# A change to a kernel

A Trainium2 kernel in Tile for eight cores. Each change is traced through the code before it is run; then its result is given, and at the end why.

## The inputs

From the reference program:

~~~python
D_MODEL = 1024
BATCH = 1
SEQ = 512
DEPTH = 1
PLE_DIM = 256
D_FF = 2816
GM_HEADS = 4
GM_HEAD_DIM = 128
GM_WIDTH = GM_HEADS * GM_HEAD_DIM
GM_CHUNK = 128
DN_HEADS = 4
DN_HEAD_DIM = 128
DN_WIDTH = DN_HEADS * DN_HEAD_DIM
DN_CHUNK = 64
N_DIR = 2
CONV_WIDTH = 5
MIX_WIDTH = GM_WIDTH + DN_WIDTH
EPS = 1e-6
SPLITS = (GM_WIDTH, 2 * GM_WIDTH, 2 * GM_WIDTH + 3 * DN_WIDTH, 2 * GM_WIDTH + 4 * DN_WIDTH,
          2 * GM_WIDTH + 4 * DN_WIDTH + N_DIR * DN_HEADS)
IN_COLS = 2 * GM_WIDTH + 4 * DN_WIDTH + 2 * N_DIR * DN_HEADS
kernel_name = 'hybrid_gmlp_gdn_macaron_encoder'
_drawn_inputs = setup_float32
def setup_float32(seed: int = 0) -> dict:
    key = jax.random.key(0)
    ks = jax.random.split(key, 32)
    f32 = jnp.float32
    L = DEPTH
    def nrm(i, shape, scale):
        return jax.random.normal(ks[i], shape, f32) * scale
    def gain(i, shape):
        return 1.0 + nrm(i, shape, 0.05)
    x = nrm(0, (BATCH, SEQ, D_MODEL), 1.0)
    p = nrm(1, (DEPTH, BATCH, SEQ, PLE_DIM), 1.0)
    a_log = jnp.log(jax.random.uniform(ks[13], (L, N_DIR, DN_HEADS), f32, 1.0, 16.0))
    dt = jnp.exp(jax.random.uniform(ks[14], (L, N_DIR, DN_HEADS), f32, math.log(1e-3), math.log(1e-1)))
    dt_bias = dt + jnp.log(-jnp.expm1(-dt))
    return {
        'x': x,
        'p': p,
        'ffn1_norm': gain(2, (L, D_MODEL)),
        'ffn1_w_gate': nrm(3, (L, D_MODEL, D_FF), D_MODEL ** -0.5),
        'ffn1_w_up': nrm(4, (L, D_MODEL, D_FF), D_MODEL ** -0.5),
        'ffn1_w_down': nrm(5, (L, D_FF, D_MODEL), D_FF ** -0.5),
        'mix_norm': gain(6, (L, D_MODEL)),
        'w_in': nrm(7, (L, D_MODEL, IN_COLS), D_MODEL ** -0.5),
        'gm_ln_g': gain(8, (L, GM_HEADS, GM_HEAD_DIM)),
        'gm_ln_b': nrm(9, (L, GM_HEADS, GM_HEAD_DIM), 0.02),
        'gm_ws': nrm(10, (L, GM_HEADS, GM_CHUNK, GM_CHUNK), GM_CHUNK ** -0.5),
        'gm_bs': 1.0 + nrm(11, (L, GM_HEADS, GM_CHUNK), 0.1),
        'dn_conv_w': nrm(12, (L, CONV_WIDTH, 3 * DN_WIDTH), CONV_WIDTH ** -0.5),
        'dn_a_log': a_log,
        'dn_dt_bias': dt_bias,
        'dn_out_norm': gain(15, (L, DN_HEAD_DIM)),
        'w_out': nrm(16, (L, MIX_WIDTH, D_MODEL), MIX_WIDTH ** -0.5),
        'ffn2_norm': gain(17, (L, D_MODEL)),
        'ffn2_w_gate': nrm(18, (L, D_MODEL, D_FF), D_MODEL ** -0.5),
        'ffn2_w_up': nrm(19, (L, D_MODEL, D_FF), D_MODEL ** -0.5),
        'ffn2_w_down': nrm(20, (L, D_FF, D_MODEL), D_FF ** -0.5),
        'ple_proj': nrm(21, (L, PLE_DIM, D_MODEL), PLE_DIM ** -0.5),
        'ple_norm': gain(22, (L, D_MODEL)),
        'ple_gate_norm': gain(23, (L, D_MODEL)),
        'ple_gate_w': nrm(24, (L, D_MODEL, D_MODEL), D_MODEL ** -0.5),
        'ple_gate_b': nrm(25, (L, D_MODEL), 0.02),
        'final_norm': gain(26, (D_MODEL,)),
    }
def setup_float32(seed=0):
    import zlib
    import numpy as np
    out = dict(_drawn_inputs(seed))
    spreads = {}
    factors = {'gm_ln_g': 3.47,
     'gm_ln_b': 8.0,
     'dn_out_norm': 3.674,
     'ffn2_norm': 3.811,
     'ple_norm': 10.168,
     'ple_gate_norm': 25.493,
     'ple_gate_b': 60.864}
    for name, (base, spread) in spreads.items():
        noise = np.random.default_rng([zlib.crc32(name.encode()), seed]).standard_normal(out[name].shape)
        drawn = base * np.exp(spread * noise) if base else spread * noise
        out[name] = __import__('jax').numpy.asarray(drawn.astype(out[name].dtype))
    for name, factor in factors.items():
        out[name] = (out[name] * factor).astype(out[name].dtype)
    return out
def setup_inputs():
    return {k: jnp.asarray(v).astype(jnp.bfloat16) for k, v in setup_float32(0).items()}
~~~

## The kernel

This version passes the check below. Parts that the changes do not touch are left out, as marked.

~~~python
import ml_dtypes
import numpy as np
import concourse.bass as bass
from concourse import mybir
AF = mybir.ActivationFunctionType
OP = mybir.AluOpType
BF = mybir.dt.bfloat16
F32 = mybir.dt.float32
I32 = mybir.dt.int32
GROUPS = [list(range(8))]
EPS = 1e-6
RB_MAGIC = 1597463007.0
def input_shard_spec():
    head = ("core_a", "core_b")
    every = ("core_a", "core_b", "hbm")
    return {
        "x": (None, every, None),
        "p": (None, None, every, None),
        "ffn1_w_gate": (None, None, every),
        "ffn1_w_up": (None, None, every),
        "ffn1_w_down": (None, every, None),
        "ffn2_w_gate": (None, None, every),
# ... lines 23 to 29 left out
def _tables():
# ... lines 31 to 34 left out
        before = (i[:, None] <= i[None, :]) if d == 0 else (i[:, None] >= i[None, :])
        strict = before & (i[:, None] != i[None, :])
        slots = [np.where(before, 0.0, -1e30), np.where(strict, 0.0, -1e30)]
        for hf in range(2):
            slots.append(before[hf * 64 + p64, :].astype(np.float64))
        for hf in range(2):
# ... lines 41 to 48 left out
        def compact(m):
            return np.concatenate([m[0:64, 0:64], m[64:128, 64:128]], axis=0)
# ... lines 51 to 59 left out
    bf = ml_dtypes.bfloat16
    return (np.stack(bts).astype(bf), np.stack(fts).astype(np.float32),
            np.eye(128).astype(bf), np.concatenate([np.eye(128, dtype=np.float32), sel], axis=1))
def kernel(tc, ins, outs):
    nc = tc.nc
    pid = nc.partition_id()
    head = pid // 2
    dirn = pid % 2
    tb_np, tf_np, id_np, cf_np = _tables()
    NB = tb_np.shape[2]
# ... lines 70 to 73 left out
    def after(dep, on):
        tc.add_manual_dep(
            dep.ins, on.ins.name,
            mybir.DependencyInfo(mybir.DependencyClass.Sync, mybir.DependencyReason.DATA),
            reason="order",
        )
    with tc.sbuf_pool(name="sb", bufs=1) as pool, tc.psum_pool(name="ps", bufs=8) as pp:
        cur = [pool]
        def T(name, shape, dt=BF, tag=None, bufs=None, pl=None):
            kw = {}
            if tag:
                kw = dict(tag=tag, bufs=bufs or 1)
            return (pl or cur[-1]).tile(shape, dt, name=name, **kw)
        def open_pool(name):
            cm = tc.tile_pool(name=name, bufs=1, reuse_waits="tile")
            cur.append(cm.__enter__())
            return cm
        def close_pool(cm):
            cur.pop()
            cm.__exit__(None, None, None)
        def PS(name, dt=F32):
            return pp.tile([128, 512 if dt == F32 else 1024], dt, name=name, tag="bank")
        V, S, G, PE, SY = nc.vector, nc.scalar, nc.gpsimd, nc.tensor, nc.sync
        every0 = [T(f"every0_{i}", [128, 8, 4, 64]) for i in range(2)]
        every1 = [T(f"every1_{i}", [128, 8, 4, 64]) for i in range(2)]
        every2 = every0
        gall = T("gall", [128, 8, 1, 16])
        frall = T("frall", [128, 8, 1, 1], F32)
        PIECES = ((0, 4), (4, 2), (6, 2))
        rs1 = [T(f"rs1_{i}", [128, 8, n, 64]) for i, (_, n) in enumerate(PIECES)]
        rs2 = rs1
        yrecv = T("yrecv", [128, 8, 2, 64])
        shared = [*[t[:] for t in every0], *[t[:] for t in every1], gall[:], frall[:], yrecv[:], *[t[:] for t in rs1]]
        with tc.collective(replica_groups=GROUPS, shared_outs=shared, sems=17) as cc, \
                tc.manual_schedule(engines={mybir.EngineType.Activation, mybir.EngineType.PE, mybir.EngineType.DVE, mybir.EngineType.Pool}):
            sem = iter(cc.sems)
            def gather(out, inp):
                s = next(sem)
                inc = cc.remote_dma_broadcast_einops(out, inp, remote_sem=s, repeat="R p a b -> S p R a b")
                cc.wait_inc(s, inc, acquire=[out])
            def alltoall(out, inp):
                s = next(sem)
                inc = cc.remote_dma_broadcast_einops(out, inp, remote_sem=s, rearrange="R p S a b -> S p R a b")
                cc.wait_inc(s, inc, acquire=[out])
            xown = T("xown", [64, 1024])
            SY.dma_start(out=xown[:], in_=ins["x"][0])
# ... lines 120 to 125 left out
            p1pool = cur[-1]
            w1g, w1u, w1d = T("w1g", [128, 8, 352]), T("w1u", [128, 8, 352]), T("w1d", [128, 3, 1024])
            cur.append(pool)
            SY.dma_start(out=w1g[:], in_=ins["ffn1_w_gate"][0].rearrange("(k p) c -> p k c", p=128))
            w1u_src = ins["ffn1_w_up"][0].rearrange("(k p) c -> p k c", p=128)
            SY.dma_start(out=w1u[:, 0:4, :], in_=w1u_src[:, 0:4, :])
            def load_ffn(g_, u_, d_, which):
                r = []
                if g_ is not None:
                    r.append(SY.dma_start(out=g_[:], in_=ins[f"ffn{which}_w_gate"][0].rearrange("(k p) c -> p k c", p=128)))
                if which == 1:
                    r.append(SY.dma_start(out=u_[:, 4:8, :], in_=w1u_src[:, 4:8, :]))
                else:
                    r.append(SY.dma_start(out=u_[:], in_=ins[f"ffn{which}_w_up"][0].rearrange("(k p) c -> p k c", p=128)))
                wd = ins[f"ffn{which}_w_down"][0]
                r.append(SY.dma_start(out=d_[:, 0:2, :], in_=wd[0:256, :].rearrange("(k p) c -> p k c", p=128)))
                r.append(SY.dma_start(out=d_[0:96, 2, :], in_=wd[256:352, :]))
                return r
            ones = T("ones", [128, 128])
            V.memset(ones[:], 1.0)
# ... lines 146 to 155 left out
            LNEXP, EXPTANH, SILU, GELU = "natural_log_exp_and_others", "exp_and_others", "silu_and_others", "gelu_apprx_tanh_and_others"
            table = S.preload_act_table_set
            def newton(v, n, name, iters=2):
# ... lines 159 to 164 left out
                for it in range(iters):
                    t = T(f"{name}_t{it}", [128, n], F32)
                    yn = T(f"{name}_y{it + 1}", [128, n], F32)
                    if n == 1:
                        V.tensor_scalar(t[:], y, y, hv[:], OP.mult, OP.mult)
                        V.tensor_scalar(yn[:], t[:], 1.5, y, OP.add, OP.mult)
                    else:
                        V.tensor_tensor(t[:], y, y, OP.mult)
                        V.scalar_tensor_tensor(t[:], t[:], -0.5, v, OP.mult, OP.mult)
                        V.scalar_tensor_tensor(yn[:], t[:], 1.5, y, OP.add, OP.mult)
                    y = yn[:]
                return y
            def rsqrt_act(src, n, scale, name):
                l = T(name + "_l", [128, n], F32)
                S.activation(l[:], src, AF.Ln, bias=epst[:], scale=scale)
                y = T(name + "_y", [128, n], F32)
                S.activation(y[:], l[:], AF.Exp, scale=-0.5)
                return y[:]
            def norm_T(parts, gcol, tag, out, before=None, wait=None, dest=None, hooks=(None, None)):
                sq = T("sq" + tag, [128, 8, 64])
                hg = T("hg" + tag, [128, 8, 64], F32)
                pn = PS("pn" + tag)
                def sums(d0, n):
                    for k in range(d0, d0 + n):
                        PE.matmul(pn[:, 0:64], ones[:], sq[:, k, :], start=k == 0, stop=k == 7)
                for i, (hp, d0, n) in enumerate(parts):
                    if before:
                        before(i)
                    if i == 1:
                        sums(*parts[0][1:])
                        if before:
                            before(2)
                    S.activation(sq[:, d0:d0 + n, :].rearrange("p k t -> p (k t)"), hp, AF.Square)
                    V.tensor_tensor(hg[:, d0:d0 + n, :], hp.rearrange("p (k t) -> p k t", k=n),
                                    gcol[:, d0:d0 + n].unsqueeze(2).to_broadcast([128, n, 64]), OP.mult)
                    if i == 0 and hooks[0]:
                        hooks[0]()
                sums(*parts[1][1:])
                if wait:
                    wait()
                y = rsqrt_act(pn[:, 0:64], 64, 1.0 / 1024, "nn" + tag)
                if hooks[1]:
                    hooks[1]()
                G.tensor_tensor(out[:, 6:8, :], hg[:, 6:8, :], y.unsqueeze(1).to_broadcast([128, 2, 64]), OP.mult)
                r = V.tensor_tensor(out[:, 0:4, :], hg[:, 0:4, :], y.unsqueeze(1).to_broadcast([128, 4, 64]), OP.mult)
                if dest:
                    gather(dest[0][:], out[:, 0:4, :])
                V.tensor_tensor(out[:, 4:6, :], hg[:, 4:6, :], y.unsqueeze(1).to_broadcast([128, 2, 64]), OP.mult)
                if dest:
                    gather(dest[1][:], out[:, 4:8, :])
                return r
            def warm(rhs, n, tag):
                pwm = PS("warm" + tag)
                for i in range(n):
                    PE.matmul(pwm[:, 0:rhs.shape[-1]], ones[:], rhs, start=True, stop=True)
            def hilo(parts, tag):
                hi, lo = T("hi" + tag, [128, 512]), T("lo" + tag, [128, 512])
                for hp, d0, n in parts:
                    cs = slice(d0 * 64, (d0 + n) * 64)
                    S.activation(hi[:, cs], hp, AF.Copy)
                    V.tensor_tensor(lo[:, cs], hp, hi[:, cs], OP.subtract)
                return hi, lo
            table(LNEXP)
            warm(ones[:], 20, "i")
# ... lines 229 to 235 left out
            n0 = T("n0", [128, 8, 64])
            n0op = norm_T([(px[0][:, 0:256], 0, 4), (px[1][:, 0:256], 4, 4)], col0[:], "x", n0, dest=every0, wait=lambda: warm(ones[:], 12, "j"))
            table(SILU)
            for dm in load_ffn(None, w1u, w1d, 1):
                after(dm, n0op)
            cols_r = T("cols_r", [40, 128])
# ... lines 242 to 245 left out
            for i in range(3):
                SY.dma_start(out=cols_r[25 + 5 * i:30 + 5 * i, :], in_=ins["dn_conv_w"][0, :, bass.ds(head * 128 + 512 * i, 128)])
            sc = T("sc", [128, 16])
            SY.dma_start(out=sc[:, 0:8], in_=ins["dn_a_log"][:, :, :].rearrange("o a b -> o (a b)").partition_broadcast(128).rearrange("p o d -> p (o d)"))
# ... lines 250 to 279 left out
            idc = T("idc", [128, 4, 64])
            def setup1(part):
                if part == 1:
                    for j in range(7, 15):
                        V.tensor_scalar(diag[:, j, :], ident, colv[:, 25 + j:26 + j], None, OP.mult)
                    return
                pc = PS("pc", BF)
                PE.transpose(pc[:, 0:40], cols_r[:], ident[0:40, 0:40])
                V.tensor_copy(colv[:], pc[:, 0:40])
                G.tensor_copy(idq[:], ident.unsqueeze(1).to_broadcast([128, 4, 128]))
                for hf in range(2):
                    hs = slice(hf * 64, (hf + 1) * 64)
                    G.tensor_copy(idc[hs, :, :], ident[hs, hs].unsqueeze(1).to_broadcast([64, 4, 64]))
                for j in range(7):
                    V.tensor_scalar(diag[:, j, :], ident, colv[:, 25 + j:26 + j], None, OP.mult)
# ... lines 295 to 299 left out
                V.tensor_scalar(hout[:], outn, 0.5, None, OP.mult)
            hout = T("hout", [128, 1], F32)
            FFW = ((0, 128), (128, 128), (256, 96))
            def merge_tail(wg, wu, eng, tag, pl):
                wm = T("wm" + tag, [128, 8, 192], pl=pl)
                for o, w_, a, n in ((0, wg, 256, 64), (128, wg, 320, 32), (64, wu, 256, 64), (160, wu, 320, 32)):
                    eng.tensor_copy(wm[:, :, o:o + n], w_[:, :, a:a + n])
                return wm
            def ffn(mov, wg, wu, wd, wm, dests, tag, mid=None):
                hT = T("hT" + tag, [128, 3, 512])
                SG = lambda i: T(f"sg{tag}{i}", [128, 512], F32, tag="sg", bufs=3, pl=pool)
                pgs = [PS(f"pg{tag}{f}") for f in range(2)]
                for kh in range(2):
                    for f in range(2):
                        for k in range(4 * kh, 4 * kh + 4):
                            PE.matmul(pgs[f][:], wg[:, k, f * 128:(f + 1) * 128], mov(k, 0, 8), start=k == 0, stop=k == 7)
                sgs = [SG(0), SG(1)]
                for f in range(2):
                    S.activation(sgs[f][:], pgs[f][:], AF.Silu)
                pA, pB, sA = PS("pA" + tag), PS("pB" + tag), SG(2)
                for k in range(8):
                    PE.matmul(pA[:], wm[:, k, 0:128], mov(k, 0, 8), start=k == 0, stop=k == 7)
                S.activation(sA[64:128, :], pA[0:64, :], AF.Silu)
                V.tensor_tensor(hT[0:64, 2, :], sA[64:128, :], pA[64:128, :], OP.mult)
                for k in range(8):
                    for hf in range(2):
                        PE.matmul(pB[hf * 64:(hf + 1) * 64, 0:256], wm[:, k, 128:192], mov(k, 4 * hf, 4 * hf + 4), start=k == 0, stop=k == 7)
# ... lines 327 to 332 left out
                for f in range(2):
# ... lines 334 to 336 left out
                    V.tensor_tensor(hT[:, f, :], sgs[f][:], pu[:], OP.mult)
                    if mid and f == 0:
                        mid(1)
                snds = [T(f"snd{tag}{piece}", [128, 8, n, 64], tag=f"snd{piece}", pl=pool) for piece, (_, n) in enumerate(PIECES)]
                pds = {}
                def down(dk, fs):
                    if dk not in pds:
                        pds[dk] = PS(f"pd{tag}{dk}")
                    if dk == 7:
                        pds[8] = PS(f"pd{tag}8")
                        for hf in range(2):
                            for f in fs:
                                m = FFW[f][1]
                                PE.matmul(pds[7 + hf][:, 0:256], wd[0:m, f, dk * 128:(dk + 1) * 128], hT[0:m, f, hf * 256:(hf + 1) * 256], start=f == 0, stop=f == 1)
                        return
                    for f in fs:
                        m = FFW[f][1]
                        PE.matmul(pds[dk][:], wd[0:m, f, dk * 128:(dk + 1) * 128], hT[0:m, f, :], start=f == 0, stop=f == 1)
                for dk in range(3):
                    down(dk, (0, 2))
                for piece, (d0, n) in enumerate(PIECES):
                    for q in range(n):
                        dk = d0 + q
                        down(dk, (1,) if dk < 3 else (0, 2, 1))
                        if dk == 7:
                            ev = S.activation(snds[piece][:, 0:4, q, :], pds[7][:, 0:256].rearrange("p (s t) -> p s t", s=4), AF.Copy)
                            V.tensor_copy(snds[piece][:, 4:8, q, :], pds[8][:, 0:256].rearrange("p (s t) -> p s t", s=4))
                            continue
                        src = pds[dk][:].rearrange("p (s t) -> p s t", s=8)
                        if q % 2:
                            ev = S.activation(snds[piece][:, :, q, :], src, AF.Copy)
                        else:
                            V.tensor_copy(snds[piece][:, :, q, :], src)
                    alltoall(dests[piece][:], snds[piece][:])
                return ev
            def reduce_piece(recv, prs, piece):
                d0, n = PIECES[piece]
                pr, o = prs[d0 // 4], (d0 % 4) * 64
                for r in range(8):
                    PE.matmul(pr[:, o:o + n * 64], halfid[:], recv[piece][:, r, :, :].rearrange("p a b -> p (a b)"),
                              start=False, stop=r == 7, skip_group_check=True)
            def reduce_norm(recv, prs, gcol, tag, out, wait, dest, hooks=(None, None)):
                parts = [(prs[0][:, 0:256], 0, 4), (prs[1][:, 0:256], 4, 4)]
                r = norm_T(parts, gcol, tag, out, lambda i: reduce_piece(recv, prs, i),
                           wait, dest, hooks)
                return parts, r
            cur.pop()
            wm1 = merge_tail(w1g, w1u, V, "1", p1pool)
            lastev = ffn(lambda k, a, b: every0[k // 4][:, a:b, k % 4, :], w1g, w1u, w1d, wm1, rs1, "a", setup1)
            close_pool(p1)
            plate = open_pool("plate")
            w2g, w2u, w2d = T("w2g", [128, 8, 352]), T("w2u", [128, 8, 352]), T("w2d", [128, 3, 1024])
            wout, plew, gw = T("wout", [128, 8, 1024]), T("plew", [128, 2, 1024]), T("gw", [128, 8, 1024])
            plen, fin = T("plen", [128, 512]), T("fin", [128, 512])
            gb_r = T("gb_r", [1, 1024])
            cur.append(pool)
            mids = []
            for j, off in ((3, 512), (4, 0)):
                mids.append(SY.dma_start(out=wz[:, j, :, :], in_=wi[:, :, bass.ds(head * 128 + off, 128)]))
            for dm in mids:
                after(dm, lastev)
            pr1 = [PS("pr1a"), PS("pr1b")]
            for dk in range(8):
# ... lines 400 to 402 left out
            n1 = T("n1", [128, 8, 64])
            h1p, n1op = reduce_norm(rs1, pr1, mixg, "m", n1, lambda: warm(n0[:].rearrange("p k t -> p (k t)"), 3, "sm"), every1)
            pab = PS("pab")
            for hf in range(2):
# ... lines 407 to 424 left out
            ghlop = V.tensor_tensor(ghl[64:128, 0, :], gv16[64:128, :], ghl[64:128, 0, :], OP.subtract)
            gather(gall[:], ghl[:])
            nmid = len(mids)
            mids.append(SY.dma_start(out=cf[:], in_=tabc[:, :]))
# ... lines 429 to 439 left out
            for hh in range(4):
                for k in range(8):
                    PE.matmul(pzg[:, hh * 64:(hh + 1) * 64], wzg[:, k, hh * 128:(hh + 1) * 128], n1[:, k, :], start=k == 0, stop=k == 7)
            S.activation(zg[:], pzg[:, 0:256], AF.Tanh, scale=0.5)
            warm(n1[:].rearrange("p k t -> p (k t)"), 1, "1")
            pm = open_pool("pm")
            pz = {}
            def zproj(j, ks):
                if j not in pz:
                    pz[j] = [PS(f"pz{j}a"), PS(f"pz{j}b")]
                for k in ks:
                    for hf in range(2):
                        PE.matmul(pz[j][hf][:, 0:256], wz[:, j, k, :], every1[k // 4][:, 4 * hf:4 * hf + 4, k % 4, :], start=k == 0, stop=k == 7)
            def zevac(j):
                r = V.tensor_copy(zp[j][:, 2:258], pz[j][0][:, 0:256])
                S.activation(zp[j][:, 258:514], pz[j][1][:, 0:256], AF.Copy)
                return r
            rows, pcv = [None] * 3, [None] * 3
            def conv(j, cs):
                if pcv[j] is None:
                    pcv[j] = PS(f"pcv{j}")
                grp = (1, 0, 2)[j]
                for c in cs:
                    for t in range(5):
                        PE.matmul(pcv[j][:, c * 128:(c + 1) * 128], zp[j][:, c * 128 + t:c * 128 + t + 128], diag[:, grp * 5 + t, :],
                                  start=t == 0, stop=t == 4)
            def silu2(j):
                rows[j] = T(f"rows{j}", [128, 4, 128])
                tw = T("tw", [128, 512], F32, tag="tw", bufs=2)
                S.activation(tw[:], pcv[j][:], AF.Tanh, scale=0.5)
                V.scalar_tensor_tensor(rows[j][:].rearrange("p c d -> p (c d)"), tw[:], 1.0, pcv[j][:], OP.add, OP.mult)
            def l2(r, nm):
                ss = l2_acts(r, nm)
                return l2_rest(r, nm, ss)
            def l2_acts(r, nm):
                jk = T("l2j" + nm, [128, 128], F32)
                ss = T("l2r" + nm, [128, 4], F32)
                for c in (2, 3):
                    S.activation(jk[:], r[:, c, :], AF.Square, accum_out=ss[:, c:c + 1])
                return ss
            def l2_rest(r, nm, ss):
                sq = T("l2s" + nm, [128, 2, 128], F32)
                V.tensor_tensor(sq[:], r[:, 0:2, :], r[:, 0:2, :], OP.mult)
                V.tensor_reduce(ss[:, 0:2], sq[:], mybir.AxisListType.X, OP.add)
                v = T("l2v" + nm, [128, 4], F32)
                V.tensor_scalar(ss[:], ss[:], 4 * EPS, None, OP.add)
                G.tensor_tensor(v[:], ss[:], nhalf[:], OP.pow)
                return v[:]
            def b4(col4):
                return col4.unsqueeze(2).to_broadcast([128, 4, 128])
            def scale4(out, in_, col4):
                for c in range(4):
                    V.tensor_scalar(out[:, c, :], in_[:, c, :], col4[:, c:c + 1], None, OP.mult)
            zproj(0, range(4))
            zproj(2, range(2))
            zproj(0, range(4, 8))
            n2h = T("n2h", [128, 8, 4, 64])
            col = dirn * 4 + head
            gs = T("gs", [128, 2, 8])
            V.tensor_copy(gs[:, 0, :].unsqueeze(2), gall[:, :, 0, bass.ds(col, 1)])
            V.tensor_copy(gs[:, 1, :].unsqueeze(2), gall[:, :, 0, bass.ds(col + 8, 1)])
            V.tensor_copy(n2h[:, 0:4].rearrange("p k s t -> p s k t"), every1[0][:, bass.ds(dirn * 4, 4), :, :])
            Mh = [tb[:, (2 + hf) * 128:(3 + hf) * 128] for hf in range(2)]
            Eh = [tb[:, (4 + hf) * 128:(5 + hf) * 128] for hf in range(2)]
            gb = T("gb", [128, 16, 128])
            G.tensor_copy(gb[:, 8:16, :], gs[:, 1, :].unsqueeze(2).to_broadcast([128, 8, 128]))
            pgc = PS("pgc")
            for hf in range(2):
                gh = gs[:, 0, :].rearrange("p (c h) -> p h c", h=2)[:, hf, :]
                bh = gs[:, 1, :].rearrange("p (c h) -> p h c", h=2)[:, hf, :]
                for slot, (lhs, rhs) in enumerate(((Mh[hf], gh), (ones[:], gh), (Eh[hf], bh))):
                    PE.matmul(pgc[:, slot * 4:slot * 4 + 4], lhs, rhs, start=hf == 0 and slot == 0, stop=hf == 1, skip_group_check=True)
            zev = zevac(0)
            V.tensor_copy(gb[:, 0:8, :], gs[:, 0, :].unsqueeze(2).to_broadcast([128, 8, 128]))
            E5 = T("E5", [128, 5, 4], F32)
            V.tensor_copy(E5[:, 0:3, :].rearrange("p a c -> p (a c)"), pgc[:, 0:12])
# ... lines 516 to 525 left out
            def decay(withb, slot, nm):
                pe = PS(nm)
                mask = tb[:, slot * 128:(slot + 1) * 128].unsqueeze(1).to_broadcast([128, 4, 128])
                PE.matmul(pe[:].rearrange("p (c m) -> p c m", c=4), ident, mask, start=True, stop=False, skip_group_check=True)
                for c in range(4):
                    o = pe[:, c * 128:(c + 1) * 128]
                    for hf in range(2):
                        PE.matmul(o, gb[:, 2 * c + hf, :], Mh[hf], start=False, stop=hf == 1 and not withb, skip_group_check=True)
                    if withb:
                        for hf in range(2):
                            PE.matmul(o, gb[:, 8 + 2 * c + hf, :], Eh[hf], start=False, stop=hf == 1, skip_group_check=True)
                return pe
            def dexp(dst, pe, cs):
                for c in cs:
                    S.activation(dst[:, c, :], pe[:, c * 128:(c + 1) * 128], AF.Exp, bias=ngc[:, c:c + 1])
# ... lines 541 to 547 left out
            kjk = T("kjk", [128, 128], F32)
            for c in (2, 3):
                S.activation(kjk[:], krow[:, c, :], AF.Square, accum_out=kss[:, c:c + 1])
            V.tensor_tensor(ksq[:], krow[:, 0:2, :], krow[:, 0:2, :], OP.mult)
            V.tensor_reduce(kss[:, 0:2], ksq[:], mybir.AxisListType.X, OP.add)
            dexp(DTb, pe2, (0,))
            kln, rkt = T("kln", [128, 4], F32), T("rkt", [128, 4], F32)
            S.activation(kln[:], kss[:], AF.Ln, bias=eps4[:])
            S.activation(rkt[:], kln[:], AF.Exp, scale=-0.5)
            rk = rkt[:]
            dexp(DTb, pe2, (1, 2, 3))
            zproj(1, range(8))
            V.tensor_copy(n2h[:, 4:8].rearrange("p k s t -> p s k t"), every1[1][:, bass.ds(dirn * 4, 4), :, :])
            dK, dQ, dE = T("dK", [128, 4, 128]), T("dQ", [128, 4, 128]), T("dE", [128, 4, 128])
            scale4(dK, idq, rk)
            nkb, kdc = T("nkb", [128, 4], F32), T("kdc", [128, 4], F32)
            for hf in range(2):
                V.tensor_copy(zp[1][:, 2 + 256 * hf:258 + 256 * hf], pz[1][hf][:, 0:256])
            V.scalar_tensor_tensor(nkb[:], rk, -1.0, beG, OP.mult, OP.mult)
            V.tensor_tensor(kdc[:], rk, ekd, OP.mult)
            DTc = T("DTc", [128, 4, 64])
            for hf in range(2):
                G.tensor_copy(DTc[hf * 64:(hf + 1) * 64, :, :], DTb[hf * 64:(hf + 1) * 64, :, hf * 64:(hf + 1) * 64])
            kd, R = T("kd", [128, 4, 128]), T("R", [128, 4, 256])
            G.tensor_tensor(kd[:], krow[:], b4(kdc[:]), OP.mult)
# ... lines 573 to 577 left out
            dexp(DT, pe1, (0, 1))
            S.activation(knT[:], pk[:], AF.Copy)
            dexp(DT, pe1, (2, 3))
            table(GELU)
# ... lines 582 to 587 left out
            def lev(l):
                return tb[:, 896 + l * 64:896 + (l + 1) * 64].unsqueeze(1).to_broadcast([128, 4, 64])
            D0 = T("D0", [128, 4, 64])
            V.scalar_tensor_tensor(D0[:], pdb[:, 512:768].rearrange("p (c m) -> p c m", c=4), -1.0, lev(6), OP.mult, OP.mult)
            pvs = []
            def f_pv(c):
                pvs.append(PS(f"pv{c}"))
                for k in range(8):
                    PE.matmul(pvs[c][:, 0:128], n2h[:, k, 2 * c:2 * c + 2, :].rearrange("p s t -> p (s t)"), wz[:, 3, k, :], start=k == 0, stop=k == 7)
            pkc = PS("pkc")
            for c in range(4):
# ... lines 599 to 619 left out
            QKT = T("QKT", [128, 4, 128])
# ... lines 621 to 625 left out
            def bank(nm):
                if nm not in banks:
                    banks[nm] = PS(nm)
                return banks[nm]
            tws = {}
            def f_tw(j):
                rows[j] = T(f"rows{j}", [128, 4, 128])
                tws[j] = T("tw", [128, 512], F32, tag="tw", bufs=2)
                S.activation(tws[j][:], pcv[j][:], AF.Tanh, scale=0.5)
            def f_rows(j):
                V.scalar_tensor_tensor(rows[j][:].rearrange("p c d -> p (c d)"), tws[j][:], 1.0, pcv[j][:], OP.add, OP.mult)
            def f_rv():
                G.tensor_tensor(R[:, :, 0:128], rows[2][:], b4(hbeta[:]), OP.mult)
            def f_gl():
                V.tensor_scalar(hbeta[:], beta, 0.5, None, OP.mult)
                V.tensor_scalar(gl12[:, 2:3], gl[:, 2:3], bcol, None, OP.mult)
                V.tensor_scalar(gl12[:, 3:4], gl[:, 1:2], bcol, None, OP.mult)
                V.scalar_tensor_tensor(gl12[:, 0:1], gl[:, 1:2], fcol, gl12[:, 2:3], OP.mult, OP.add)
                V.scalar_tensor_tensor(gl12[:, 1:2], gl[:, 2:3], fcol, gl12[:, 3:4], OP.mult, OP.add)
            hbeta, gl12 = T("hbeta", [128, 4], F32), T("gl12", [128, 4], F32)
            def f_gv(c):
                S.activation(gv[:, c * 128:(c + 1) * 128], pvs[c][:, 0:128], AF.Gelu_apprx_tanh)
            def f_pkk():
                for c in range(4):
                    cs = slice(c * 128, (c + 1) * 128)
                    PE.matmul(bank("pkk")[:, cs], knT[:, cs], knT[:, cs], start=True, stop=True)
            def f_d7():
                for c in range(4):
                    PE.transpose(pdb[:, c * 128:(c + 1) * 128], DT7[:, c, :], ident)
            def f_d7s():
                S.activation(D7[:].rearrange("p c m -> p (c m)"), pdb[:, 0:512], AF.Copy)
            def f_n7():
                V.scalar_tensor_tensor(N7[:], bank("pkk")[:].rearrange("p (c m) -> p c m", c=4), -1.0, D7[:], OP.mult, OP.mult)
            def f_stats(c):
                bst = T(f"bst{c}", [128, 6], F32)
                V.bn_stats(bst[:], gv[:, c * 128:(c + 1) * 128])
                V.bn_aggr(mv[:, c, :], bst[:])
            def f_lr():
                V.tensor_scalar(lr[:], mv[:, :, 1], EPS, None, OP.add)
                G.tensor_tensor(lr[:], lr[:], nhalf[:, 0:2], OP.pow)
            def f_ln_v():
                for c in range(2):
                    V.tensor_scalar(vt[:, c, :], gv[:, c * 128:(c + 1) * 128], mv[:, c, 0:1], lr[:, c:c + 1], OP.subtract, OP.mult)
            def f_ln_g():
                G.tensor_tensor(vt[:], vt[:], lng[:].unsqueeze(1).to_broadcast([128, 2, 128]), OP.mult)
                G.tensor_tensor(vln[:], vt[:], lnb_[:].unsqueeze(1).to_broadcast([128, 2, 128]), OP.add)
            def f_puu(ks):
                for k in ks:
                    PE.matmul(bank("puu")[:, 0:256], wz[:, 4, k, :], n2h[:, k, :, :], start=k == 0, stop=k == 7)
            def f_ws():
                pw = PS("pw", BF)
                PE.transpose(pw[:, 0:128], ws_r[:], ident)
                S.activation(wsT[:], pw[:, 0:128], AF.Copy)
            def f_kd():
                V.tensor_scalar(kdf[:], kd[:], fcol, None, OP.mult)
                V.tensor_scalar(kdb[:], kd[:], bcol, None, OP.mult)
            qs = {}
            def f_qa():
                jk = T("l2jq", [128, 128], F32)
                ss = qs["ss"] = T("l2rq", [128, 4], F32)
                for c in range(4):
                    S.activation(jk[:], rows[1][:, c, :], AF.Square, accum_out=ss[:, c:c + 1])
            def f_qb():
                ss, v = qs["ss"], T("l2vq", [128, 4], F32)
                V.tensor_scalar(ss[:], ss[:], 4 * EPS, None, OP.add)
                G.tensor_tensor(v[:], ss[:], nhalf[:], OP.pow)
                qs["rq"] = v[:]
            def f_qn():
                G.tensor_tensor(dQ[:], idq[:], b4(qs["rq"]), OP.mult)
                V.scalar_tensor_tensor(rqe[:], qs["rq"], 128.0 ** -0.5, eG, OP.mult, OP.mult)
            def zevac_v(j):
                for hf in range(2):
                    V.tensor_copy(zp[j][:, 2 + 256 * hf:258 + 256 * hf], pz[j][hf][:, 0:256])
            def f_dE():
                G.tensor_tensor(dE[:], idq[:], b4(rqe[:]), OP.mult)
            def f_pq():
                for c in range(4):
                    PE.matmul(bank("pq")[:, c * 128:(c + 1) * 128], rows[1][:, c, :], dQ[:, c, :], start=True, stop=True)
            def f_qnT():
                S.activation(qnT[:], bank("pq")[:], AF.Copy, scale=128.0 ** -0.5)
            def f_pqk():
                for c in range(4):
                    cs = slice(c * 128, (c + 1) * 128)
                    PE.matmul(bank("pqk")[:, cs], knT[:, cs], qnT[:, cs], start=True, stop=True)
            def f_qkt():
                V.tensor_tensor(QKT[:], bank("pqk")[:].rearrange("p (c m) -> p c m", c=4), DT[:], OP.mult)
            def z2(*ks):
                return lambda: zproj(2, ks)
            def call(f, *a):
                return lambda: f(*a)
# ... lines 716 to 725 left out
            CH = ((1, 2), (0, 3))
            hvs = [slice(hf * 64, (hf + 1) * 64) for hf in range(2)]
            XY = [XY1[:, :, 1:3, :], XY1[:, :, 0:4:3, :]]
            for l in range(2, 7):
                P = [None, None]
# ... lines 731 to 777 left out
            def f_sol(s_):
                for i in range(2):
                    PE.matmul(sol[s_][:, i * 256:(i + 1) * 256], ZTs[s_][:, i, :], tRs[s_][:, i, :], start=True, stop=True)
            def f_un(s_, j):
                S.activation(un[s_][:, :, j, :], sol[s_][:].rearrange("p (c j d) -> p c j d", c=2, j=2)[:, :, j, :], AF.Copy)
# ... lines 783 to 792 left out
            def uc(c):
                return un[where[c][0]][:, where[c][1], 0, :]
            def nwc(c):
                return un[where[c][0]][:, where[c][1], 1, :]
            S.activation(gu[:], bank("puu")[:, 0:256], AF.Gelu_apprx_tanh)
            AT = [T(f"AT{i}", [128, 128]) for i in range(2)]
# ... lines 799 to 807 left out
            QS = ((1, pQa, 0), (2, pQa, 1), (0, pQb, 0), (3, pQb, 1))
            def pq_mm(js):
                for j, (c, pQ, i) in enumerate(QS):
                    if j in js:
                        PE.matmul(pQ[:, i * 128:(i + 1) * 128], rows[1][:, c, :], dE[:, c, :], start=True, stop=False)
                        PE.matmul(pQ[:, i * 128:(i + 1) * 128], nwc(c), QKT[:, c, :], start=False, stop=True)
# ... lines 814 to 819 left out
            def step_a(nm, cf_, cb_):
                psts[nm] = PS(nm)
                PE.matmul(psts[nm][:, 0:128], kdf[:, cf_, :], uc(cf_), start=True, stop=False)
                PE.matmul(psts[nm][:, 0:128], kdb[:, cb_, :], uc(cb_), start=False, stop=False)
            def step_b(nm, i, s_in):
                PE.matmul(psts[nm][:, 0:128], AT[i][:], s_in[:], start=False, stop=True)
                so = T(nm + "s", [128, 128])
                S.activation(so[:], psts[nm][:, 0:128], AF.Copy)
                return so
# ... lines 829 to 839 left out
            OS = ((1, poi, 0), (2, poi, 1), (0, poo, 0), (3, poo, 1))
# ... lines 841 to 900 left out
            def wo(part, i):
                for dk in range(4 * i, 4 * i + 4):
                    for kt in range(4 * part, 4 * part + 4):
                        rhs = ygm[:, kt, :] if kt < 4 else ydn[:, kt - 4, :]
                        PE.matmul(ph[i][:, dk % 4 * 64:(dk % 4 + 1) * 64], wout[:, kt, dk * 128:(dk + 1) * 128], rhs,
                                  start=False, stop=kt == 7, skip_group_check=True)
# ... lines 907 to 909 left out
            php = [(ph[0][:, 0:256], 0, 4), (ph[1][:, 0:256], 4, 4)]
            norm_T(php, ffn2g, "f", n2, lambda i: wo(1, i) if i < 2 else None, dest=every2, wait=lambda: warm(h1hi[:], 4, "sf"))
            table(SILU)
            h2hi, h2lo = hilo(php, "2")
            warm(n2[:].rearrange("p k t -> p (k t)"), 6, "2")
            eh = T("eh", [128, 512], F32)
            ej, es = T("er_j", [128, 512], F32), T("er_s", [128, 1], F32)
            S.activation(ej[:], pe_[:], AF.Square, accum_out=es[:])
            def ple_norm(part):
                if part == 1:
                    return
                pes = PS("pes")
                PE.matmul(pes[:, 0:1], cf[:, 128:256], es[:], start=True, stop=True)
                ev, er = T("er_v", [128, 1], F32), T("er_y", [128, 1], F32)
                V.tensor_scalar(ev[:], pes[:, 0:1], 1.0 / 1024, EPS, OP.mult, OP.add)
                G.tensor_tensor(er[:], ev[:], nhalf[:, 0:1], OP.pow)
                V.tensor_scalar(eh[:], pe_[:], er[:], 0.5, OP.mult, OP.mult)
                G.tensor_tensor(eh[:], eh[:], plen[:], OP.mult)
            ffn(lambda k, a, b: every2[k // 4][:, a:b, k % 4, :], w2g, w2u, w2d, wm2, rs2, "b", ple_norm)
            pr2 = [PS("pr2a"), PS("pr2b")]
            for i in range(2):
                PE.matmul(pr2[i][:, 0:256], ident, h2hi[:, i * 256:(i + 1) * 256], start=True, stop=False, skip_group_check=True)
                PE.matmul(pr2[i][:, 0:256], ident, h2lo[:, i * 256:(i + 1) * 256], start=False, stop=False, skip_group_check=True)
            n3 = T("n3", [128, 8, 64])
            pgt, ph3 = [PS("pgta"), PS("pgtb")], [PS("ph3a"), PS("ph3b")]
            h3hi, h3lo = T("hi3", [128, 512]), T("lo3", [128, 512])
            pr3 = [pr2[0][:, 0:256], pr2[1][:, 0:256]]
            def hi3(hf):
                S.activation(h3hi[:, hf * 256:(hf + 1) * 256], pr3[hf], AF.Copy)
            def lo3(hf):
                cs = slice(hf * 256, (hf + 1) * 256)
                V.tensor_tensor(h3lo[:, cs], pr3[hf], h3hi[:, cs], OP.subtract)
            def hook0():
                hi3(0)
                lo3(0)
            def resid(hf, i):
                for q in (2 * i, 2 * i + 1):
                    for j, part in enumerate((h3hi, h3lo)):
                        dk = hf * 4 + q
                        PE.matmul(ph3[i][hf * 64:(hf + 1) * 64, q % 2 * 128:(q % 2 + 1) * 128], part[:, dk * 64:(dk + 1) * 64], ident, start=j == 0, stop=j == 1)
            def wait3():
                resid(0, 0)
                resid(0, 1)
                warm(h2hi[:], 2, "sp")
            reduce_norm(rs2, pr2, pleg, "p", n3, wait3, None, (hook0, lambda: hi3(1)))
            lo3(1)
            table(EXPTANH)
            def gate(i):
                for k in range(8):
                    for hf in range(2):
                        PE.matmul(pgt[i][hf * 64:(hf + 1) * 64, 0:256], n3[:, k, :], gw[:, k, hf * 512 + i * 256:hf * 512 + (i + 1) * 256], start=k == 0, stop=False)
                for hf in range(2):
                    PE.matmul(pgt[i][hf * 64:(hf + 1) * 64, 0:256], onerow[:, 0:64], gb_r[:, hf * 512 + i * 256:hf * 512 + (i + 1) * 256], start=False, stop=True)
            gate(0)
            resid(1, 0)
            gate(1)
            resid(1, 1)
            pfr = PS("pfr")
            fss = []
            for i in range(2):
                th, h4 = T(f"th{i}", [128, 256], F32), T(f"h4{i}", [128, 256], F32)
                fj, fs = T(f"fr_j{i}", [128, 256], F32), T(f"fr_s{i}", [128, 1], F32)
                S.activation(th[:], pgt[i][:, 0:256], AF.Tanh, scale=0.5)
                V.scalar_tensor_tensor(h4[:], th[:], 1.0, eh[:, i * 256:(i + 1) * 256], OP.add, OP.mult)
                V.tensor_tensor(h4[:], h4[:], ph3[i][:, 0:256], OP.add)
                fss.append((fj, h4, fs))
                fo = T(f"fo{i}", [128, 256])
                G.tensor_tensor(fo[:], h4[:], fin[:, i * 256:(i + 1) * 256], OP.mult) if i == 0 else V.tensor_tensor(fo[:], h4[:], fin[:, 256:512], OP.mult)
                gather(every1[i][:].rearrange("p r a b -> p r (a b)").unsqueeze(2), fo[:].unsqueeze(1))
            for i, (fj, h4, fs) in enumerate(fss):
                S.activation(fj[:], h4[:], AF.Square, accum_out=fs[:])
                PE.matmul(pfr[:, 0:1], cf[:, 128:256], fs[:], start=i == 0, stop=i == 1)
            fv, fr = T("fr_v", [128, 1], F32), T("fr_y", [128, 1, 1], F32)
            V.tensor_scalar(fv[:], pfr[:, 0:1], 1.0 / 1024, EPS, OP.mult, OP.add)
            G.tensor_tensor(fr[:, :, 0], fv[:], nhalf[:, 0:1], OP.pow)
            gather(frall[:], fr[:])
            for i in range(2):
                src = every1[i][:].rearrange("p r a b -> p r (a b)")
                fout = T(f"fout{i}", [128, 8, 256])
                for r in range(8):
                    if r < 5:
                        V.tensor_scalar(fout[:, r, :], src[:, r, :], frall[:, r, 0, :], None, OP.mult)
                    else:
                        S.activation(fout[:, r, :], src[:, r, :], AF.Copy, scale=frall[:, r, 0, :])
                for hf in range(2):
                    SY.dma_start(
                        out=outs[0][0].rearrange("(r t) d -> t r d", t=64)[:, :, hf * 512 + i * 256:hf * 512 + (i + 1) * 256],
                        in_=fout[hf * 64:(hf + 1) * 64, :, :])
            for dm in late:
                after(dm, zev)
            close_pool(pf)
            cur.pop()
            close_pool(plate)
~~~

## The check

Each version is built for the chip and then run in the instruction-level simulator with its race detector on. The run must end, and the outputs must be finite and agree with the reference within bounds. A version can fail by a data race, a semaphore race, a deadlock, NaN or inf, wrong values, a read of memory that it has not written, or a refusal by the build. The simulator fills memory that was never written with NaN and refuses most reads of bytes that still belong to an earlier tile. Tile gives a tile its slot at its first write; tiles of one tag take their slots in the order in which the code first writes them, while other ready work may be reordered; a deadlock over slots is found when the kernel is built. The race detector takes semaphore waits and drains, with what follows from them, as order. Queue order serves between TensorE's matmuls and transposes, except in the row-tile case below; on another engine it does not order a compute instruction's write after an earlier compute instruction's read, whatever the distance. It also counts as data races, when nothing orders them, two engines on one PSUM bank and 32-partition quadrant, reads included; two matmuls from different row tiles of one tiling mode into one bank and quadrant; and two Pool instructions in which different Q7 cores both read or both write the same 16 partitions, the cores being counted from each operand's start partition. A wait on an engine's compute instruction covers its earlier compute instructions. Most reads of SBUF or PSUM bytes last written under another tensor's name are refused, padding included.

## Change 1, to the kernel above

~~~diff
--- before.py
+++ after.py
@@ -94,8 +94,12 @@
         def PS(name, dt=F32):
             return pp.tile([128, 512 if dt == F32 else 1024], dt, name=name, tag="bank")
         V, S, G, PE, SY = nc.vector, nc.scalar, nc.gpsimd, nc.tensor, nc.sync
-        every0 = [T(f"every0_{i}", [128, 8, 4, 64]) for i in range(2)]
-        every1 = [T(f"every1_{i}", [128, 8, 4, 64]) for i in range(2)]
+        PARTS = ((0, 2), (2, 2), (4, 4))
+        every0 = [T(f"every0_{i}", [128, 8, n, 64]) for i, (_, n) in enumerate(PARTS)]
+        every1 = [T(f"every1_{i}", [128, 8, n, 64]) for i, (_, n) in enumerate(PARTS)]
+        def blk(every, k, a, b):
+            i = min(k // 2, 2)
+            return every[i][:, a:b, k - PARTS[i][0], :]
         every2 = every0
         gall = T("gall", [128, 8, 1, 16])
         frall = T("frall", [128, 8, 1, 1], F32)
@@ -104,7 +108,7 @@
         rs2 = rs1
         yrecv = T("yrecv", [128, 8, 2, 64])
         shared = [*[t[:] for t in every0], *[t[:] for t in every1], gall[:], frall[:], yrecv[:], *[t[:] for t in rs1]]
-        with tc.collective(replica_groups=GROUPS, shared_outs=shared, sems=17) as cc, \
+        with tc.collective(replica_groups=GROUPS, shared_outs=shared, sems=20) as cc, \
                 tc.manual_schedule(engines={mybir.EngineType.Activation, mybir.EngineType.PE, mybir.EngineType.DVE, mybir.EngineType.Pool}):
             sem = iter(cc.sems)
             def gather(out, inp):
@@ -205,13 +209,18 @@
                 y = rsqrt_act(pn[:, 0:64], 64, 1.0 / 1024, "nn" + tag)
                 if hooks[1]:
                     hooks[1]()
-                G.tensor_tensor(out[:, 6:8, :], hg[:, 6:8, :], y.unsqueeze(1).to_broadcast([128, 2, 64]), OP.mult)
-                r = V.tensor_tensor(out[:, 0:4, :], hg[:, 0:4, :], y.unsqueeze(1).to_broadcast([128, 4, 64]), OP.mult)
+                def mul(e, a, b):
+                    return e.tensor_tensor(out[:, a:b, :], hg[:, a:b, :], y.unsqueeze(1).to_broadcast([128, b - a, 64]), OP.mult)
+                r = mul(V, 0, 2)
                 if dest:
-                    gather(dest[0][:], out[:, 0:4, :])
-                V.tensor_tensor(out[:, 4:6, :], hg[:, 4:6, :], y.unsqueeze(1).to_broadcast([128, 2, 64]), OP.mult)
+                    gather(dest[0][:], out[:, 0:2, :])
+                mul(G, 6, 8)
+                mul(V, 2, 4)
                 if dest:
-                    gather(dest[1][:], out[:, 4:8, :])
+                    gather(dest[1][:], out[:, 2:4, :])
+                mul(V, 4, 6)
+                if dest:
+                    gather(dest[2][:], out[:, 4:8, :])
                 return r
             def warm(rhs, n, tag):
                 pwm = PS("warm" + tag)
@@ -309,9 +318,9 @@
                 hT = T("hT" + tag, [128, 3, 512])
                 SG = lambda i: T(f"sg{tag}{i}", [128, 512], F32, tag="sg", bufs=3, pl=pool)
                 pgs = [PS(f"pg{tag}{f}") for f in range(2)]
-                for kh in range(2):
+                for d0, n in PARTS:
                     for f in range(2):
-                        for k in range(4 * kh, 4 * kh + 4):
+                        for k in range(d0, d0 + n):
                             PE.matmul(pgs[f][:], wg[:, k, f * 128:(f + 1) * 128], mov(k, 0, 8), start=k == 0, stop=k == 7)
                 sgs = [SG(0), SG(1)]
                 for f in range(2):
@@ -382,7 +391,7 @@
                 return parts, r
             cur.pop()
             wm1 = merge_tail(w1g, w1u, V, "1", p1pool)
-            lastev = ffn(lambda k, a, b: every0[k // 4][:, a:b, k % 4, :], w1g, w1u, w1d, wm1, rs1, "a", setup1)
+            lastev = ffn(lambda k, a, b: blk(every0, k, a, b), w1g, w1u, w1d, wm1, rs1, "a", setup1)
             close_pool(p1)
             plate = open_pool("plate")
             w2g, w2u, w2d = T("w2g", [128, 8, 352]), T("w2u", [128, 8, 352]), T("w2d", [128, 3, 1024])
@@ -449,7 +458,7 @@
                     pz[j] = [PS(f"pz{j}a"), PS(f"pz{j}b")]
                 for k in ks:
                     for hf in range(2):
-                        PE.matmul(pz[j][hf][:, 0:256], wz[:, j, k, :], every1[k // 4][:, 4 * hf:4 * hf + 4, k % 4, :], start=k == 0, stop=k == 7)
+                        PE.matmul(pz[j][hf][:, 0:256], wz[:, j, k, :], blk(every1, k, 4 * hf, 4 * hf + 4), start=k == 0, stop=k == 7)
             def zevac(j):
                 r = V.tensor_copy(zp[j][:, 2:258], pz[j][0][:, 0:256])
                 S.activation(zp[j][:, 258:514], pz[j][1][:, 0:256], AF.Copy)
@@ -498,7 +507,8 @@
             gs = T("gs", [128, 2, 8])
             V.tensor_copy(gs[:, 0, :].unsqueeze(2), gall[:, :, 0, bass.ds(col, 1)])
             V.tensor_copy(gs[:, 1, :].unsqueeze(2), gall[:, :, 0, bass.ds(col + 8, 1)])
-            V.tensor_copy(n2h[:, 0:4].rearrange("p k s t -> p s k t"), every1[0][:, bass.ds(dirn * 4, 4), :, :])
+            for i in range(2):
+                V.tensor_copy(n2h[:, 2 * i:2 * i + 2].rearrange("p k s t -> p s k t"), every1[i][:, bass.ds(dirn * 4, 4), :, :])
             Mh = [tb[:, (2 + hf) * 128:(3 + hf) * 128] for hf in range(2)]
             Eh = [tb[:, (4 + hf) * 128:(5 + hf) * 128] for hf in range(2)]
             gb = T("gb", [128, 16, 128])
@@ -557,7 +567,7 @@
             rk = rkt[:]
             dexp(DTb, pe2, (1, 2, 3))
             zproj(1, range(8))
-            V.tensor_copy(n2h[:, 4:8].rearrange("p k s t -> p s k t"), every1[1][:, bass.ds(dirn * 4, 4), :, :])
+            V.tensor_copy(n2h[:, 4:8].rearrange("p k s t -> p s k t"), every1[2][:, bass.ds(dirn * 4, 4), :, :])
             dK, dQ, dE = T("dK", [128, 4, 128]), T("dQ", [128, 4, 128]), T("dE", [128, 4, 128])
             scale4(dK, idq, rk)
             nkb, kdc = T("nkb", [128, 4], F32), T("kdc", [128, 4], F32)
@@ -925,7 +935,7 @@
                 G.tensor_tensor(er[:], ev[:], nhalf[:, 0:1], OP.pow)
                 V.tensor_scalar(eh[:], pe_[:], er[:], 0.5, OP.mult, OP.mult)
                 G.tensor_tensor(eh[:], eh[:], plen[:], OP.mult)
-            ffn(lambda k, a, b: every2[k // 4][:, a:b, k % 4, :], w2g, w2u, w2d, wm2, rs2, "b", ple_norm)
+            ffn(lambda k, a, b: blk(every2, k, a, b), w2g, w2u, w2d, wm2, rs2, "b", ple_norm)
             pr2 = [PS("pr2a"), PS("pr2b")]
             for i in range(2):
                 PE.matmul(pr2[i][:, 0:256], ident, h2hi[:, i * 256:(i + 1) * 256], start=True, stop=False, skip_group_check=True)
@@ -965,7 +975,7 @@
             gate(1)
             resid(1, 1)
             pfr = PS("pfr")
-            fss = []
+            fss, gat = [], (rs1[0], every1[2])
             for i in range(2):
                 th, h4 = T(f"th{i}", [128, 256], F32), T(f"h4{i}", [128, 256], F32)
                 fj, fs = T(f"fr_j{i}", [128, 256], F32), T(f"fr_s{i}", [128, 1], F32)
@@ -974,8 +984,8 @@
                 V.tensor_tensor(h4[:], h4[:], ph3[i][:, 0:256], OP.add)
                 fss.append((fj, h4, fs))
                 fo = T(f"fo{i}", [128, 256])
-                G.tensor_tensor(fo[:], h4[:], fin[:, i * 256:(i + 1) * 256], OP.mult) if i == 0 else V.tensor_tensor(fo[:], h4[:], fin[:, 256:512], OP.mult)
-                gather(every1[i][:].rearrange("p r a b -> p r (a b)").unsqueeze(2), fo[:].unsqueeze(1))
+                V.tensor_tensor(fo[:], h4[:], fin[:, i * 256:(i + 1) * 256], OP.mult)
+                gather(gat[i][:].rearrange("p r a b -> p r (a b)").unsqueeze(2), fo[:].unsqueeze(1))
             for i, (fj, h4, fs) in enumerate(fss):
                 S.activation(fj[:], h4[:], AF.Square, accum_out=fs[:])
                 PE.matmul(pfr[:, 0:1], cf[:, 128:256], fs[:], start=i == 0, stop=i == 1)
@@ -984,17 +994,21 @@
             G.tensor_tensor(fr[:, :, 0], fv[:], nhalf[:, 0:1], OP.pow)
             gather(frall[:], fr[:])
             for i in range(2):
-                src = every1[i][:].rearrange("p r a b -> p r (a b)")
-                fout = T(f"fout{i}", [128, 8, 256])
-                for r in range(8):
-                    if r < 5:
-                        V.tensor_scalar(fout[:, r, :], src[:, r, :], frall[:, r, 0, :], None, OP.mult)
-                    else:
-                        S.activation(fout[:, r, :], src[:, r, :], AF.Copy, scale=frall[:, r, 0, :])
-                for hf in range(2):
-                    SY.dma_start(
-                        out=outs[0][0].rearrange("(r t) d -> t r d", t=64)[:, :, hf * 512 + i * 256:hf * 512 + (i + 1) * 256],
-                        in_=fout[hf * 64:(hf + 1) * 64, :, :])
+                src = gat[i][:].rearrange("p r a b -> p r (a b)")
+                for q in range(2):
+                    fout = T(f"fout{i}{q}", [128, 4, 256])
+                    for r in range(4):
+                        row, scale = src[:, 4 * q + r, :], frall[:, 4 * q + r, 0, :]
+                        if r < (3, 2)[q]:
+                            V.tensor_scalar(fout[:, r, :], row, scale, None, OP.mult)
+                        elif q == 1 and r == 2:
+                            G.tensor_scalar(fout[:, r, :], row, scale, None, OP.mult)
+                        else:
+                            S.activation(fout[:, r, :], row, AF.Copy, scale=scale)
+                    for hf in range(2):
+                        SY.dma_start(
+                            out=outs[0][0].rearrange("(r t) d -> t r d", t=64)[:, 4 * q:4 * q + 4, hf * 512 + i * 256:hf * 512 + (i + 1) * 256],
+                            in_=fout[hf * 64:(hf + 1) * 64, :, :])
             for dm in late:
                 after(dm, zev)
             close_pool(pf)
~~~

### Trace

1. The diff, in order.
 - `every0`, `every1`: two tiles of [128,8,4,64] each become three, with widths 2, 2 and 4 from `PARTS`; `blk` indexes them.
 - `sems=17` becomes 20.
 - `norm_T`: the products are split 0:2, 6:8 (Pool), 2:4, 4:6, with three gathers.
 - `ffn`: the gate loop walks `PARTS`. `mov` and `zproj` go through `blk`.
 - `n2h`: copies come from `every1[0]`, `[1]` and later `[2]`.
 - Output tail: `gat = (rs1[0], every1[2])` replaces `every1[0]`, `every1[1]` as gather targets; `fo` is on VectorE for both halves.
 - `fout`: two [128,8,256] tiles become four of [128,4,256]; one row goes to Pool; eight output DMAs instead of four.

2. `blk` by hand. `i = min(k // 2, 2)`: k=0 gives tile 0 column 0; k=1 gives tile 0 column 1; k=3 gives tile 1 column 1; k=4 gives tile 2 column 0; k=7 gives tile 2 column 3. Every index is inside its width. The moving operand stays [128,8,64] = 512 columns for the gate, and [128,4,64] = 256 for `zproj`. Bytes per partition are 8·(2+2+4)·64·2 = 8192, equal to the old pair.

3. Semaphores. Each gather or alltoall takes one `next(sem)`. Before: three `norm_T` calls with two gathers each make 6, two `ffn` calls with three alltoalls make 6, `gall` 1, `frall` 1, `fo` 2; that is 16, and the shared buffer `yrecv`, whose transfer is in left-out lines, accounts for the 17th. After: 9+6+1+1+2+1 = 20, the new constant. Each semaphore serves one transfer, so no wait can be met by another transfer's increments.

4. `norm_T`. Does each gather follow its products? `gather(dest[0][:], out[:, 0:2, :])` reads what `mul(V, 0, 2)` writes. The second reads 2:4 after `mul(V, 2, 4)`. The third reads 4:8, written by `mul(V, 4, 6)` and `mul(G, 6, 8)`, both traced before it, so Tile waits for both. With `dest` None, all four products still run and n3 is complete. Pool reads only SBUF here: `hg` and the result of `rsqrt_act`. This part closes.

5. Gate loop. Trips (0,2), (2,2), (4,4) give k = 0..7 once per `f`, `start` at k=0 and `stop` at k=7. The two groups have separate banks, so neither start clears the other's bits, as the Trainium skill's PSUM page describes them per bank and quadrant.

6. `n2h`. For i=0 the destination `n2h[:, 0:2]` viewed p s k t is [128,4,2,64], and the source `every1[0][:, ds(dirn*4,4)]` is [128,4,2,64]; i=1 fills 2:4; the later copy fills 4:8 from width 4. All eight columns are written.

7. Reuse of the `every` tiles across cores. A peer's gather into `every2 = every0` needs the peer to have received `rs1` and then later exchanges. Each core sends its `rs1` pieces only after the gate, up and `pA`/`pB` products have read `every0`, because `hT` depends on them. So the sends carry the order back to the peers. `every1[2]` in the tail: its readers, `zproj` and `n2h`, feed the mixer results that go out through `yrecv`, long before `fo`. That causal chain closes those two targets.

8. Is the same true of `gat[0] = rs1[0]`? `rs2 = rs1`, so the second `ffn` delivers its piece 0 there: `alltoall(dests[piece][:], snds[piece][:])`. Its reader is `reduce_piece(rs2, pr2, 0)`: eight `PE.matmul(pr..., halfid[:], recv[piece][:, r, :, :]...)`. Now `gather(gat[0]..., fo)` on core B writes slot B of `rs1[0]` on every core, A included.

9. What must hold before B sends `fo`? B needs its own n3, hence all three pieces from A. A sends pieces 0, 1 and 2 from `snds`, which depend on `hT` and `wd`, not on `rs1[0]`. A's `reduce_piece` for piece 0 comes later in A's TensorE stream, and needs piece 0 from all peers plus `pr2`.

10. Does A tell B anything after reading `rs1[0]`? After `reduce_norm(rs2, pr2, pleg, "p", n3, wait3, None, ...)`, `dest` is None, so no gather leaves. A's next message is its own `fo` gather into `rs1[0]`, which B does not await before sending. Thus A's reads and B's write have no semaphore chain between them.

11. Does a local wait close it? `cc.wait_inc(s, inc, acquire=[out])` is on the receiver: it orders A's later `fout` reads after the arrival, and A's own tracking can order A's instructions. It does not hold B's DMA. The first round through `rs1` differed: after `reduce_piece` each core sent the n1 gathers, and a peer's second alltoall came after receiving them. The skill on DMA says ordering comes from a completion semaphore; none goes from A's reduction to B's send. The one entry that could matter is a ready signal inside the collective; the printed code names `shared_outs` once at entry and shows no signal per transfer.

12. Values if it happens: B's `fo` bytes would replace B's partial sums of piece 0 in A. With the cores in step the reads probably finish first and numbers come out right, so the fault appears as unordered accesses rather than as certain wrong values.

13. The output tail. Rows: q=0 has r=0..2 on VectorE and r=3 on ScalarE; q=1 has r=0,1 on VectorE, r=2 on Pool, r=3 on ScalarE. All four rows of each `fout` are written. Pool takes an SBUF row and a [128,1] fp32 scalar, no PSUM. `frall[:, 4*q+r, 0, :]` covers 0..7. DMAs cover token blocks 4q..4q+3, and halves are disjoint. Size is 4·2048 bytes, same as before. `fo` on VectorE has SBUF operands at partition 0.

14. Weighing. Counts, shapes, engines and coverage hold. The remaining fault is the remote write of `fo0` into `rs1[0]` against the peer's TensorE reads in `reduce_piece`, missing an ordering message on any schedule. The residual doubt is an unseen handshake in the collective. The forecast is a data race across cores on `rs1[0]`.

Verdict before the run: it fails with a data race (chance of passing: 25 in 100).

### Result

The version failed with a data race.

~~~text
concourse.bass_interp.WorkerRaceCondition: Worker process crashed during simulation: 1 (exit code 1), 2 (exit code 1), 3 (exit code 1), 4 (exit code 1), 6 (exit code 1), 7 (exit code 1), 8 (exit code 1)
Worker 1 raised bass_rust.RaceCondition: Multi-core race on rs1_0_115: prior op issued by core 5, current op issued by core 5 (detected on core 0)
WRITE(rs1_0_115) without proper synchronization with prior op WRITE(rs1_0_115) that updates collective_14_88 to 8, but this WRITE only waited on collective_14_88 >= 0.
Prior Instruction I-1560 :  PL RemoteDMABroadcastHostgenTriggerAnt wait:S[Activation_88]>=90 out=[dt.bfloat16@rs1_0_115_set:[[2048, 128], [1, 2048]]] in=[dt.bfloat16@sndb0_1537_set:[[2048, 128], [1, 2048]]] contiguous_bytes=512 remote_sem=115 remote_sem_name=collective_14_88 local_sem_update=SyncUpdate(sync_type='semaphore', id=136, ant_name='DMAHOSTGEN3_88', update_mode='sem-add-imm', update_value=16, update_reg=None) src_stride_d=512 src_stride_i=262144 src_stride_j=0 dst_stride_s=512 dst_stride_i=262144 dst_stride_j=0 dim_i=128 dim_j=1 dst_shared=False cce=0 cce_dtype=0 replica_group_size=8 [cut]
Current Instruction I-1721 :  PL RemoteDMABroadcastHostgenTriggerAnt wait:S[DVE_88]>=163 out=[dt.bfloat16@rs1_0_115_set:[[2048, 128], [1, 2048]]] in=[dt.bfloat16@fo0_1719_set:[[256, 128], [1, 256]]] contiguous_bytes=512 remote_sem=118 remote_sem_name=collective_17_88 local_sem_update=SyncUpdate(sync_type='semaphore', id=135, ant_name='DMAHOSTGEN2_88', update_mode='sem-add-imm', update_value=16, update_reg=None) src_stride_d=0 src_stride_i=262144 src_stride_j=0 dst_stride_s=512 dst_stride_i=262144 dst_stride_j=0 dim_i=128 dim_j=1 dst_shared=False cce=0 cce_dtype=0 replica_group_size=8 port_peer [cut]
Prior Instruction Traceback:
File "kernel.py", line 938, in kernel
ffn(lambda k, a, b: blk(every2, k, a, b), w2g, w2u, w2d, wm2, rs2, "b", ple_norm)
File "kernel.py", line 379, in ffn
alltoall(dests[piece][:], snds[piece][:])
~~~

## Trying a fix

Steps 8 to 10 found it: core 5's fo0 gather, I-1721, rewrites core 0's rs1_0 after I-1560 with no message back from core 0, hence collective_14 >= 0. The target needs such a message; every0[2] has one, since rs2 sends follow its readers.

~~~diff
--- before.py
+++ after.py
@@ -976,5 +976,5 @@
             resid(1, 1)
             pfr = PS("pfr")
-            fss, gat = [], (rs1[0], every1[2])
+            fss, gat = [], (every0[2], every1[2])
             for i in range(2):
                 th, h4 = T(f"th{i}", [128, 256], F32), T(f"h4{i}", [128, 256], F32)
~~~

Each core's gate and `pB` products read every0[2] before `hT`, and the rs2 sends depend on `hT`. A peer's `fo` depends on n3, so on those sends from all cores. That orders earlier reads and writes of every0[2] before the new gather. The tile is [128, 8, 4, 64], as rs1[0] is, and stays in `shared`; semaphores and space are unchanged. The remaining risk is a second fault in the changed tail, such as the Pool row. Chance of passing: 88 in 100.

The patched version passed the check.

The run confirms that the patched version passes; it was not run on a chip. The patch cures the fault: `fo0` moves to a buffer whose earlier use the `rs2` sends acknowledge. Of the change, only the choice of `rs1[0]` as a target is given up, and the second target, `every1[2]`, needs no mending. The feared Pool row raised no report. The forecast leaves out the `pA` products, which read `every0[2]` before the printed write of `hT[0:64, 2, :]`, and the up products, likely readers of `every0[2]` too, in left-out lines. The writes of `hT` from `pB` are in left-out lines as well.

## Why change 1 failed

The deciding rule is settled from the tools' source: `cc.wait_inc` by default executes nothing and holds no engine; it declares a count on the receiver, and that core's later accesses to the acquired buffer wait for it. A sender therefore learns that its push landed only from something the receiver sends afterwards.

Before the change the `fo` targets were `every1[0]` and `every1[1]`, and the later n2 and `rs2` exchanges carried that acknowledgement.

On a chip only the checker objects, likely (not run): core 5 runs its whole n3 work and `gate(0)` between the pushes, though no semaphore guarantees the order.

The trace in hindsight. The forecast was right. Steps 9 and 10 decided it, and they hold: a core needs only what its peer sends before reducing, and "`dest` is None, so no gather leaves". The trace paired the `fo0` push with the peer's reads in `reduce_piece`; the message names the sender's own earlier push. Both lack the same acknowledgement.

Recounted: 6+6+1+1+2+1 = 17 and 9+6+1+1+2+1 = 20. Counted from 0 in the order of the code, with the `yrecv` transfer before the n2 gathers, the second `ffn`'s piece 0 is `collective_14` and `fo0` is `collective_17`, as printed.

Step 1 miscounts a detail: the loop over `i` puts one row per half on Pool, two in all. Step 3's `yrecv` transfer and step 7's mixer chain rest on left-out lines; step 12's timing is a guess. The failing run settles the doubt about a hidden handshake: none ordered these pushes.

To carry over. When a change reuses a shared buffer as the target of a later push, check that the later push waits for something that each receiver sent, directly or through other cores, after it had received and read the earlier contents; the sender's own receive count does not show that its push landed elsewhere.
